# A change to a kernel

A Trainium2 kernel in raw Bass. Each change is traced through the code before it is run; then its result is given, and at the end why.

## The inputs

From the reference program:

~~~python
D_MODEL = 1024
BATCH = 1
SEQ = 256
DEPTH = 2
D_MIX = D_MODEL
HEAD_DIM = 64
M_WIDTH = D_MIX // 2
M_HEAD_DIM = 128
M_HEADS = M_WIDTH // M_HEAD_DIM
M_CHUNK = 64
CONV_W = 4
B_WIDTH = D_MIX // 4
B_HEADS = B_WIDTH // HEAD_DIM
MOBA_BLOCK = 256
MOBA_TOPK = 3
N_WIDTH = D_MIX // 4
N_HEADS = N_WIDTH // HEAD_DIM
CMP_LEN = 32
CMP_STRIDE = 16
CMP_HIDDEN = 128
SEL_BLOCK = 64
SEL_TOPK = 16
WINDOW = 512
Q_BLOCK = 64
D_FF = 4 * D_MODEL
ROPE_THETA = 500000.0
ROT_DIM = HEAD_DIM // 4
NORM_EPS = 1e-6
NEG = -1e30
BIG = 1e9
SPLITS = ((M_WIDTH,) * 4 + (M_HEADS, M_HEADS)
          + (B_WIDTH,) * 3
          + (N_WIDTH,) + (HEAD_DIM,) * 6
          + (3 * N_HEADS,))
D_IN = sum(SPLITS)
SPLIT_POINTS = tuple(int(v) for v in np.cumsum(SPLITS)[:-1])
CHUNK = 64
Q_BLOCK_2 = 128
N_HEADS_DIFF = 4
DIFF_V_DIM = 2 * HEAD_DIM
N_HEADS_SB = 8
N_HEADS_FOX = 8
W_DIFF = N_HEADS_DIFF * DIFF_V_DIM
W_SB = N_HEADS_SB * HEAD_DIM
W_FOX = N_HEADS_FOX * HEAD_DIM
def setup_inputs(seed=0):
    out = dict(first_inputs(seed))
    for name, value in second_inputs(seed + 1).items():
        if name != "x":
            out[name + "_2"] = value
    return out
def setup_inputs(seed=0):
    import zlib
    import numpy as np
    out = dict(_drawn_inputs(seed))
    spreads = {}
    factors = {'m_norm': 4.388,
     'moba_qk_norm': 8.0,
     'nsa_q_norm': 8.0,
     'nsa_k_norm': 8.0,
     'cmp_pe': 8.0,
     'diff_subln_2': 7.181,
     'pre_norm_2': 2.988,
     'post_norm_2': 4.612}
    for name, (base, spread) in spreads.items():
        noise = np.random.default_rng([zlib.crc32(name.encode()), seed]).standard_normal(out[name].shape)
        drawn = base * np.exp(spread * noise) if base else spread * noise
        out[name] = __import__('jax').numpy.asarray(drawn.astype(out[name].dtype))
    for name, factor in factors.items():
        out[name] = (out[name] * factor).astype(out[name].dtype)
    return out
~~~

## The kernel

This version passes the check below. Parts that the changes do not touch are left out, as marked.

~~~python
from contextlib import ExitStack
import numpy as np
import concourse.bass as bass
from concourse import mybir
F32 = mybir.dt.float32
F32R = mybir.dt.float32r
BF16 = mybir.dt.bfloat16
ALU = mybir.AluOpType
ACT = mybir.ActivationFunctionType
AX = mybir.AxisListType
LOG_EXP = "natural_log_exp_and_others"
P = 128
T = 256
NT = T // P
D = 1024
KD = D // P
L = 2
HD = 64
EPS = 1e-6
# ... lines 20 to 22 left out
MH = 4
NC_CMP = 15
# ... lines 25 to 74 left out
def hybrid_blocks(nc, x, w_in, b_if, conv_qk, m_norm, moba_qk_norm, nsa_q_norm, nsa_k_norm, cmp_pe,
# ... lines 76 to 96 left out
    def step(*key):
        steps.append(key)
# ... lines 99 to 160 left out
    def single(bank, *key):
        use(key, bank)
        step(*key)
    for l in range(L):
# ... lines 165 to 178 left out
                        head_steps(("att1", l), h, stage, 4)
        def m_scores(h, b):
            single(b, "mlstm", l, "S", h)
        def m_values(h, b):
            single(b, "mlstm", l, "O", h)
        for bp, j in enumerate(PROJ1):
            for q in range(4):
# ... lines 186 to 211 left out
                if p == 12:
                    single(0, "turn", l, 4)
                    single(4, "turn", l, 0)
                    single(5, "turn", l, 1)
                    step("vec_b", l, 0)
                    step("m_exp", l, 0)
                if p == 13:
                    step("vec_b", l, 1)
                    single(1, "m_rows", l, 1)
                if p == 14:
                    step("vec_b", l, 2)
# ... lines 223 to 256 stand in the diff
                    m_scores(1, 2)
                    m_values(0, 5)
# ... lines 259 to 264 stand in the diff
                    step("conv_silu", l)
        for p, f in enumerate((4, 5, 6, 7, 0), 28):
# ... lines 267 to 282 stand in the diff
            for i in range(2):
                use(("ff1", l, t, i), 4 + 2 * (t % 2) + i)
# ... lines 285 to 373 left out
    with ExitStack() as ctx:
        def sb(name, shape, dt=F32):
            return ctx.enter_context(nc.sbuf_tensor(name, shape, dt))
        def sem(name):
            return ctx.enter_context(nc.semaphore(name))
        bank = [ctx.enter_context(nc.psum_tensor(f"bank{b}", [P, 512], F32)) for b in range(8)]
# ... lines 380 to 391 left out
        mix = sb("mix", [P, NT, KMIX2 * P])
        gain = sb("gain", [P, D])
        arena = sb("arena", [P, ARENA])
# ... lines 395 to 412 left out
        blocks = sb("blocks", [P, 32 * NC_CMP + 32 - NC_CMP])
# ... lines 414 to 417 left out
        vc_diag = sb("vc_diag", [P, 4, HD])
        p_cmp = sb("p_cmp", [P, NT, 4, 32])
# ... lines 420 to 438 left out
        def part(lo, *shape):
            return shaped(arena[:, lo:lo + int(np.prod(shape))], shape)
# ... lines 441 to 444 left out
        half_neg = few(8)
        v_ss, v_ms, v_r, v_t = few(NT, NVEC), few(NT, NVEC), few(NT, NVEC), few(NT, NVEC)
        gif, g_e, g_lf, g_F, g_a, m_tok, e_m, m_den = (few(NT, 8) for _ in range(8))
# ... lines 448 to 453 left out
        h_ss, h_ms, h_rs = few(NT, MH), few(NT, MH), few(NT, MH)
        lam, y_ss = few(4), few(4)
        r_diag = part(6144, NT, P)
        rest = part(0, NT, RESTW)
        squares = part(2856, NT, NVEC, HD)
        conv_in = part(2856, KD, T + 3)
        h_num = part(2856, NT, MH, 129)
        m_probs = part(3888, 2, 384)
        p_cmpT = part(4928, NT, P)
        cmp_homes = [xn[:, 0, :].rearrange("p (b c) -> p b c", b=2), xn[:, 1, :].rearrange("p (b c) -> p b c", b=2),
                     mix[:, :, D:D + 512], gain[:, :].rearrange("p (b c) -> p b c", b=2)]
        def cmp_weights(v, a):
            return cmp_homes[2 * v + a // 8][:, a % 8 // 4, a % 4 * P:(a % 4 + 1) * P]
        intra = part(5672, MH, 384)
        o_gate = part(7208, NT, MH, P)
        v_aug = part(8232, NT, MH, 130)
        m_qk = xn[:, :, :].rearrange("p i (c t) -> p (i c) t", t=T)
        u_hi = [exact(f"u_hi{b}", arena_at, 2048 * b, 4, T) for b in range(2)]
        u_lo = [exact(f"u_lo{b}", arena_at, 2048 * b + 1024, 4, T) for b in range(2)]
        u_full = part(4096, 2, 512)
        relu = part(5120, 2, 512)
        mixT1_hi = [exact(f"mixT1_hi{g}", arena_at, lo, 4, T) for g, lo in enumerate((2856, 0))]
        mixT1_lo = [exact(f"mixT1_lo{g}", arena_at, lo, 4, T) for g, lo in enumerate((3880, 1440))]
        values = part(0, 3, NT, 512)
# ... lines 478 to 491 left out
        raw_arrived = [sem(f"raw_arrived{s}") for s in range(SLOTS)]
        unit_done = sem("unit_done")
        hi_ready = sem("hi_ready")
        lo_ready = {"vector": sem("lo_ready_vector"), "pool": sem("lo_ready_pool")}
        x_loaded = [sem(f"x_loaded{h}") for h in range(2)]
        prm_rows_loaded, post_loaded = sem("prm_rows_loaded"), sem("post_loaded")
# ... lines 498 to 504 stand in the diff
        half_neg_set = sem("half_neg_set")
        out_stored = sem("out_stored")
        vector_step, scalar_step, pool_step = sem("vector_step"), sem("scalar_step"), sem("pool_step")
        x_tile_ready, sumsq_ready, rstd_ready, xn_ready = sem("x_tile_ready"), sem("sumsq_ready"), sem("rstd_ready"), sem("xn_ready")
        turned_hi = sem("turned_hi")
        gate_abs, gate_log = sem("gate_abs"), sem("gate_log")
# ... lines 511 to 526 stand in the diff
        stick_log = sem("stick_log")
        y_sumsq, y_ms, y_rstd = sem("y_sumsq"), sem("y_ms"), sem("y_rstd")
        def filled(eng, key):
            eng.wait_ge(bank_filled[bank_of[key]], nth[key] + 1)
        def drained(eng, key):
            eng.wait_ge(bank_freed[bank_of[key]], nth[key] + 1)
# ... lines 533 to 541 left out
        def heads_of(kind, l):
            def pair(t, p, h):
# ... lines 544 to 625 left out
        def _(pe):
# ... lines 627 to 701 left out
            def turn(key, src, chunks):
# ... lines 703 to 706 left out
            def even_odd_tokens(l, key):
                for i in range(NT):
                    drained(pe, ("proj", 0, l, 6, i))
# ... lines 710 to 723 left out
            def head_inputs(kind, l, stage, h):
                both = range(NT)
                inputs = {
                    ("att1", "S", 0): [("turn", l, 0), ("turn", l, 1)],
                    ("att1", "S", 4): [("turn", l, 2), ("turn", l, 3)],
                    ("att1", "V", 0): [("proj", 0, l, j, i) for j in (5, 6) for i in both],
                    ("diff", "S", 0): [("turn2", l, u) for u in range(4)],
                    ("diff", "V", 0): [("proj", 1, l, 2, i) for i in both],
                    ("stick", "Z", 0): [("proj", 1, l, j, i) for j in (4, 5) for i in both],
                    ("stick", "V", 0): [("proj", 1, l, 6, i) for i in both],
                    ("fox", "S", 0): [("proj", 1, l, j, i) for j in (8, 9) for i in both],
                    ("fox", "V", 0): [("proj", 1, l, 10, i) for i in both]}
# ... lines 736 to 742 stand in the diff
                last = "bias" if kind == "fox" else "scores"
                blocks = ((0, 0), (P, 1))
                for lo, i in blocks:
                    cols = (i + 1) * P
                    for c, (key, q, k, *_) in enumerate(pair):
# ... lines 748 to 774 left out
            def head_stage(kind, l, stage, h):
# ... lines 776 to 792 left out
                else:
                    g, r = divmod(h, GROUPS[kind])
                    last = kind == "diff" or r == GROUPS[kind] - 1
                    drained(pe, (*name, "T", h))
# ... lines 797 to 817 left out
            for l in range(L):
                n0 = 2 * l
                for s in timeline[0][l]:
# ... lines 821 to 830 left out
                    elif kind == "params":
# ... lines 832 to 835 left out
                    elif kind == "gate_sum":
                        pe.wait_ge(const_loaded, 16)
# ... lines 838 to 844 stand in the diff
                        close(mm, s)
                    elif kind == "turn":
# ... lines 847 to 850 left out
                        turn(s, vec[:, :, :, :].rearrange("p i s d -> p i (s d)"),
# ... lines 852 to 867 left out
                    elif kind == "cmp":
# ... lines 869 to 875 stand in the diff
                            g, at_col = 32 * (a % 4), NC_CMP * (16 * v + a)
                            mm = pe.matmul(ps[g:g + 32, v * P:(v + 1) * P], blocks[:, at_col:at_col + 32], cmp_weights(v, a),
# ... lines 878 to 880 left out
                    elif kind == "hidden":
                        ps = open_bank(s)
                        drained(pe, ("hidden_parts", l))
# ... lines 884 to 886 left out
                        close(mm, s)
# ... lines 888 to 894 stand in the diff
                        close(mm, s)
                    elif kind == "cmp_kT":
# ... lines 897 to 900 left out
                    elif kind == "cmp_s":
                        if s[2]:
                            continue
                        drained(pe, ("turn", l, 5))
                        drained(pe, ("cmp_kT", l))
# ... lines 906 to 921 left out
                    elif kind == "cmp_o":
                        drained(pe, ("cmp_pT", l))
# ... lines 924 to 936 left out
                    elif kind == "mlstm":
                        h = s[3]
                        drained(pe, ("mlstm", l, "S", h))
                        if h == 0:
                            drained(pe, ("proj", 0, l, 2, 0))
                            drained(pe, ("proj", 0, l, 2, 1))
# ... lines 943 to 947 left out
                    elif kind == "att1":
# ... lines 949 to 955 stand in the diff
                        if f % 2 == 0:
                            drained(pe, ("mix_turn", 0, l, f // 2))
                        finish_unit(out_unit_products(s, ("out", 0, l), mixT1_hi[f // 4][:, f % 4, :], mixT1_lo[f // 4][:, f % 4, :],
                                                      f == 4), s)
                    elif kind == "tail" and s[1] == "out":
                        drained(pe, ("mix_turn", 0, l, 1))
# ... lines 962 to 975 left out
            for l in range(L):
                for s in timeline[1][l]:
# ... lines 978 to 999 left out
                    elif kind == "turn2":
                        pe.wait_ge(vec_ready, 2 * L + l + 1)
# ... lines 1002 to 1016 left out
                    elif kind == "stick" and s[2] == "V":
# ... lines 1018 to 1020 left out
                        drained(pe, ("stick", l, "R", h))
# ... lines 1022 to 1027 left out
                        if r == 3:
                            close(mm, ("stick", l, "O", g))
                    elif kind == "mix_turn":
                        _, _, _, g, i = s
# ... lines 1032 to 1038 stand in the diff
                        if f % 4 == 0:
                            for i in range(NT):
                                drained(pe, ("mix_turn", 1, l, f // 4, i))
# ... lines 1042 to 1047 left out
        def _(act):
            step = [0]
            n_split = [0]
            def link(ins):
                step[0] += 1
                ins.then_inc(scalar_step, 1)
                act.wait_ge(scalar_step, step[0])
            def free(ins, key):
                ins.then_inc(bank_freed[bank_of[key]], 1)
                drained(act, key)
# ... lines 1058 to 1072 left out
            def turned(key, dst):
                ps = src(key)
                act.activation(dst, ps[:, :].rearrange("p (c t) -> p c t", c=dst.shape[1]), ACT.Copy).then_inc(turned_hi, 1)
# ... lines 1076 to 1114 left out
            for l in range(L):
                for s in timeline[0][l]:
# ... lines 1117 to 1170 left out
                    elif kind == "turn" and s[2] != 4:
                        u = s[2]
                        free(act.activation(vecT[:, 2 * u:2 * u + 2, :], src(s)[:, :].rearrange("p (c t) -> p c t", c=2), ACT.Copy), s)
                    elif kind == "conv_silu":
                        act.wait_ge(conv_done, 8 * (l + 1))
                        act.activation(m_qk, m_qk, ACT.Silu).then_inc(conv_silu, 1)
# ... lines 1177 to 1186 stand in the diff
                        load_gain(2 * l + 1)
                    elif kind == "hidden":
                        ps = src(s)
                        act.activation(hid[:, 0, :, 0:NC_CMP], ps[:, 0:32].rearrange("p (v c) -> p v c", c=16)[:, :, 0:NC_CMP],
                                       ACT.Exp, scale=-1.0).then_inc(hid_exp, 1)
                    elif kind == "cmp_kT":
                        free(act.activation(kcT[:, :], src(s)[:, 0:NC_CMP], ACT.Copy), s)
                    elif kind == "cmp_soft":
                        act.wait_ge(cmp_shifted, l + 1)
                        act.activation(p_cmp[:, :, :, 0:NC_CMP], p_cmp[:, :, :, 0:NC_CMP], ACT.Exp, scale=SCALE).then_inc(cmp_exp, 1)
                    elif kind == "cmp_pT":
                        free(act.activation(p_cmpT[:, :, :], src(s)[:, 0:T].rearrange("p (i t) -> p i t", i=NT), ACT.Copy), s)
                    elif kind == "mlstm" and s[2] == "O":
# ... lines 1200 to 1202 left out
                        for i in range(NT):
                            ins = act.activation(sq_out[:, :], ps[:, 129 * i:129 * i + P], ACT.Square,
# ... lines 1205 to 1286 left out
        def _(pool):
            step = [0]
            n_split = [0]
            def link(ins):
                step[0] += 1
                ins.then_inc(pool_step, 1)
                pool.wait_ge(pool_step, step[0])
# ... lines 1294 to 1302 left out
            def row_rstd(n):
                for i in range(NT):
                    pool.wait_ge(sumsq_ready, NT * n + i + 1)
                    r = rstd[:, n, i:i + 1]
                    link(pool.tensor_scalar(ms[:, n, i:i + 1], ss[:, n, i:i + 1], 1.0 / D, EPS, ALU.mult, ALU.add))
                    ins = pool.tensor_tensor(r, ms[:, n, i:i + 1], half_neg[:, 0:1], ALU.pow)
                    if n < 2 * L and n % 2:
                        link(ins)
                        ins = pool.tensor_tensor(r, r, r, ALU.mult)
                    ins.then_inc(rstd_ready, 1)
            pool.memset(masks[:, :], 1.0).then_inc(warm_set, 1)
# ... lines 1314 to 1319 stand in the diff
                    if s in unit_no:
                        split_to(unit_no[s] + AHEAD)
# ... lines 1322 to 1325 left out
                    elif kind == "m_exp":
                        u = s[2]
                        pool.wait_ge(intra_exp, 2 * l + u + 1)
# ... lines 1329 to 1331 left out
                        for h in (2 * u, 2 * u + 1):
                            link(pool.tensor_tensor(intra[:, h, 0:P], intra[:, h, 0:P], le, ALU.mult))
                            pool.tensor_tensor(intra[:, h, 2 * P:3 * P], intra[:, h, 2 * P:3 * P], le, ALU.mult).then_inc(intra_masked, 1)
                    elif kind == "cmp_kv":
                        pool.wait_ge(kc_ms, l + 1)
                        pool.tensor_tensor(kc_s[0:NC_CMP, 2:3], kc_s[0:NC_CMP, 1:2], half_neg[0:NC_CMP, 0:1], ALU.pow).then_inc(kc_rstd, 1)
                    elif kind == "evac" and s[3] == 3:
                        for i in range(NT):
                            drained(pool, ("proj", 0, l, 3, i))
                            if l == 0 and i == 0:
# ... lines 1342 to 1351 stand in the diff
                    if s in unit_no:
                        split_to(unit_no[s] + AHEAD)
                    elif kind == "proj_tile":
                        split_to(unit_no["proj", 1, l, 0, 2] + s[3])
# ... lines 1356 to 1362 stand in the diff
                        link(pool.tensor_tensor(y_diff, y_diff, h_rs.unsqueeze(3).broadcast_to([P, NT, MH, P]), ALU.mult))
# ... lines 1364 to 1367 left out
                        for i in range(NT):
                            link(pool.tensor_tensor(y_diff[:, i], y_diff[:, i], sg.unsqueeze(1).broadcast_to([P, MH, P]), ALU.mult))
                        pool.tensor_tensor(mix[:, :, 0:512].rearrange("p i (h d) -> p i h d", d=P), y_diff,
                                           gates[:, :, 0, :].rearrange("p i (h d) -> p i h d", d=P), ALU.mult).then_inc(diff_mixed, 1)
                    elif kind == "post_norm":
                        i = s[2]
                        pool.wait_ge(y_ms, NT * s[1] + i + 1)
                        pool.tensor_tensor(y_rs[:, i:i + 1], y_mean[:, i:i + 1], half_neg[:, 0:1], ALU.pow).then_inc(y_rstd, 1)
        @block.vector
        def _(dve):
# ... lines 1378 to 1380 left out
            def link(ins):
                step[0] += 1
                ins.then_inc(vector_step, 1)
                dve.wait_ge(vector_step, step[0])
            def free(ins, key):
                ins.then_inc(bank_freed[bank_of[key]], 1)
                drained(dve, key)
# ... lines 1388 to 1400 left out
            def tt(out, a, b, op):
                link(dve.tensor_tensor(out, a, b, op))
            def signal(sem_):
                dve.tensor_copy(flag[:, 0:1], flag[:, 1:2]).then_inc(sem_, 1)
# ... lines 1405 to 1432 left out
            def factor_diag(n):
                dve.wait_ge(rstd_ready, NT * n + NT)
                for i in range(NT):
                    ins = dve.tensor_scalar(r_diag[:, i, :], ident, rstd[:, n, i:i + 1], None, ALU.mult)
# ... lines 1437 to 1440 left out
            def rope(s0, s1):
# ... lines 1442 to 1452 left out
                dve.tensor_tensor(b, t[2], t[3], ALU.add).then_inc(vec_ready, 1)
            def row_max(name, h, mask):
                key, n = (*name, "S", h), nth_head(*name, h)
                ps, dst, mx = src(key), probs[:, h % 3, :], row_mx[:, h % 2, :]
# ... lines 1457 to 1468 left out
            for l in range(L):
# ... lines 1470 to 1474 left out
                def mean_squares(v0, v1, idx):
                    dve.wait_ge(squared, idx)
                    link(dve.tensor_reduce(v_ss[:, :, v0:v1], squares[:, :, v0:v1, :], AX.X, ALU.add))
                    dve.tensor_scalar(v_ms[:, :, v0:v1], v_ss[:, :, v0:v1], 1.0 / HD, EPS, ALU.mult, ALU.add).then_inc(vec_ms, 1)
# ... lines 1479 to 1485 left out
                def epilogue1(g):
# ... lines 1487 to 1491 left out
                    dst = mix[:, :, lo:lo + 256].rearrange("p i (h d) -> p h i d", d=HD)
                    if g:
                        tt(row_inv, row_inv, n_gate[:, :, 4 * g:4 * g + 4].rearrange("p i h -> p h i"), ALU.mult)
# ... lines 1495 to 1506 stand in the diff
                        split_to(unit_no[s] + AHEAD)
# ... lines 1508 to 1511 left out
                    elif kind == "r_row":
# ... lines 1513 to 1528 stand in the diff
                                               ff_hi[:, :, :, :].rearrange("p l k c -> p (l k c)").bitcast(F32), ALU.subtract))
                    elif kind == "gate_log":
                        for i in range(NT):
                            drained(dve, ("proj", 0, l, 4, i))
# ... lines 1533 to 1535 left out
                        tt(gif, rest[:, :, 0:8], bif[:, l, :].unsqueeze(1).broadcast_to([P, NT, 8]), ALU.add)
# ... lines 1537 to 1540 left out
                        dve.tensor_tensor(lf, lf, e, ALU.subtract).then_inc(logf_ready, 1)
                    elif kind == "gate_sum":
# ... lines 1543 to 1549 stand in the diff
                        link(dve.tensor_scalar(rows[0:4, 1, :], rows[0:4, 0, :], -1.0, None, ALU.mult))
                        if l == 0:
                            dve.wait_ge(rows_cleared, 1)
# ... lines 1553 to 1566 left out
                    elif kind == "vec_b":
# ... lines 1568 to 1577 left out
                            link(dve.tensor_copy(vec[:, :, 15, :], vec[:, :, 14, :]))
                        elif s[2] == 3:
# ... lines 1580 to 1585 stand in the diff
                            ins = dve.tensor_tensor(blocksT[:, :, 8 * r:8 * r + 8, :], t[:, :, :, r:r + NC_CMP],
                                                    pe_cols[:, :, 8 * r:8 * r + 8].unsqueeze(3).broadcast_to([P, 2, 8, NC_CMP]), ALU.add)
                            if r:
# ... lines 1589 to 1599 stand in the diff
                            ps = src(s)[:, c * T:(c + 1) * T]
                            link(dve.tensor_scalar(intra[:, h, 0:T], ps, g_a[:, 0, h:h + 1], 0.0, ALU.add, ALU.min))
                            ins = dve.tensor_scalar(intra[:, h, T:T + P], ps[:, P:T], g_a[:, 1, h:h + 1], 0.0, ALU.add, ALU.min)
                            if c == 1:
# ... lines 1604 to 1610 stand in the diff
                        link(dve.reciprocal(n_gate, n_gate))
                    elif kind == "evac" and s[3] in FEATURE1:
                        if s[3] == 0:
                            drained(dve, ("r_row", 2 * l))
# ... lines 1615 to 1620 left out
                    elif kind == "conv":
# ... lines 1622 to 1626 left out
                        for tap in range(1, 4):
                            ins = dve.scalar_tensor_tensor(acc, conv_in[:, c, tap:tap + T], conv_col(l, tap, c), acc,
                                                           ALU.mult, ALU.add)
                            if tap == 3:
                                ins.then_inc(conv_done, 1)
                            else:
                                link(ins)
                    elif kind == "hidden":
                        ps = src(s)
                        dve.wait_ge(hid_exp, l + 1)
                        link(dve.tensor_scalar(hid[:, 0, :, 0:NC_CMP], hid[:, 0, :, 0:NC_CMP], 1.0, None, ALU.add))
# ... lines 1638 to 1644 stand in the diff
                        for h in range(4):
                            ins = dve.tensor_copy(vc_diag[32 * h:32 * h + NC_CMP, h, :], ps[0:NC_CMP, HD:2 * HD])
                            if h < 3:
                                link(ins)
                            else:
                                free(ins, s)
                        tt(kc_n[:, 1, :], kc_n[:, 0, :], kc_n[:, 0, :], ALU.mult)
                        link(dve.tensor_reduce(kc_s[0:NC_CMP, 0:1], kc_n[:, 1, :], AX.X, ALU.add))
                        dve.tensor_scalar(kc_s[0:NC_CMP, 1:2], kc_s[0:NC_CMP, 0:1], 1.0 / HD, EPS, ALU.mult, ALU.add).then_inc(kc_ms, 1)
# ... lines 1654 to 1663 left out
                    elif kind == "cmp_soft":
# ... lines 1665 to 1667 left out
                        dve.tensor_tensor(pc, pc, c_mx.unsqueeze(3).broadcast_to([P, NT, 4, NC_CMP]), ALU.subtract).then_inc(cmp_shifted, 1)
# ... lines 1669 to 1673 left out
                        dve.tensor_tensor(pc, pc, seen_.unsqueeze(2).broadcast_to([P, NT, 4, NC_CMP]), ALU.mult).then_inc(cmp_ready, 1)
                    elif kind == "cmp_o":
                        dst = mix[:, :, 768:1024]
                        free(dve.tensor_tensor(dst, dst, src(s)[:, :].rearrange("p (i c) -> p i c", i=NT), ALU.add), s)
                    elif kind == "mlstm" and s[2] == "S":
                        h = s[3]
                        ps = src(s)
                        dve.wait_ge(intra_masked, MH * l + h + 1)
                        free(dve.scalar_tensor_tensor(m_probs[:, h % 2, :], ps[:, 0:384], M_SCALE, intra[:, h, :],
                                                      ALU.mult, ALU.mult), s)
                    elif kind == "att1":
                        if s[2] == "S":
# ... lines 1686 to 1711 stand in the diff
                    elif kind == "square":
                        t = s[2]
                        for i in range(2):
                            n = 16 * l + 2 * t + i
                            split_to(at_unit[("ff1", l, t, i)] + AHEAD - 1)
                            drained(dve, ("ff1", l, t, i))
# ... lines 1718 to 1723 left out
            for l in range(L):
                def combine_diff(g):
                    first, second = probs[:, (2 * g) % 3, :], probs[:, (2 * g + 1) % 3, :]
                    inv, factor = row_inv[:, 0:2, :], row_inv[:, 2, :]
# ... lines 1728 to 1732 left out
                    dve.scalar_tensor_tensor(first[:, P:3 * P], second[:, P:3 * P], factor[:, 1:2], first[:, P:3 * P],
                                             ALU.mult, ALU.add).then_inc(diff_weights, 1)
                def epilogue_diff(g):
# ... lines 1736 to 1741 left out
                    if g == 3:
                        dve.tensor_scalar(h_ms, h_ss, 1.0 / P, EPS, ALU.mult, ALU.add).then_inc(h_ms_ready, 1)
                def gated(name, p, g, weights):
                    ov = src(name)[:, :].rearrange("p (h i d) -> p h i d", h=4, i=NT)
                    lo = 512 * p + 256 * g
                    dst = mix[:, :, lo:lo + 256].rearrange("p i (h d) -> p h i d", d=HD)
                    gate = gates[:, :, p, 256 * g:256 * g + 256].rearrange("p i (h d) -> p h i d", d=HD)
                    if g == 0:
                        for i in range(NT):
# ... lines 1751 to 1764 stand in the diff
                    kind = s[0]
                    if s in unit_no:
# ... lines 1767 to 1773 left out
                    elif kind == "evac" and s[3] in FEATURE2:
                        if s[3] == 4:
                            drained(dve, ("r_row", 4 + l))
# ... lines 1777 to 1782 left out
                    elif kind == "forget_f":
                        drained(dve, ("r_row", 4 + l))
                        free(dve.tensor_tensor(rows[0:8, 2, :], src(s)[0:8, 0:T], r_row[0:8, :], ALU.mult), s)
                        link(dve.tensor_scalar(rows[0:8, 2, :], rows[0:8, 2, :], f_bias[:, l:l + 1], None, ALU.add))
                    elif kind == "forget_log":
                        f, e = rows[0:8, 2, :], rows[0:8, 1, :]
                        dve.scalar_tensor_tensor(e, f, -1.0, f, ALU.mult, ALU.min).then_inc(gate_abs, 1)
                        dve.wait_ge(gate_log, L + l + 1)
# ... lines 1791 to 1795 left out
                        for at_row in (32, 96):
                            ins = dve.tensor_tensor(row_stack[at_row:at_row + 8, :], rows[0:8, 0, :],
# ... lines 1798 to 1800 left out
                            else:
                                ins.then_inc(a_ready, 1)
# ... lines 1803 to 1805 left out
                        dve.tensor_reduce(lam[:, 0:2], prod, AX.X, ALU.add).then_inc(lam_dots, 1)
# ... lines 1807 to 1835 left out
                    elif kind == "post_norm":
# ... lines 1837 to 1843 left out
                        for half in range(2):
# ... lines 1845 to 1849 left out
                            ins = dve.tensor_tensor(x_sb[:, i, c], x_sb[:, i, c], o_tmp[:, :], ALU.add)
# ... lines 1851 to 1871 left out
~~~

## The check

Each version is built for the chip and then run in the instruction-level simulator with its race detector on. The run must end, and the outputs must be finite and agree with the reference within bounds. A version can fail by a data race, a semaphore race, a deadlock, NaN or inf, wrong values, a read of memory that it has not written, or a refusal by the build. The simulator fills memory that was never written with NaN and refuses most reads of bytes that still belong to an earlier tile.

## Change 1, to the kernel above

~~~diff
--- before.py
+++ after.py
@@ -223,34 +223,31 @@
                     step("m_exp", l, 1)
                 if p == 15:
                     step("vec_b", l, 3)
-                if p == 14:
+                if p == 13:
                     use(("hidden_parts", l), 0)
                     step("cmp", l, 0)
-                if p == 15:
+                if p == 14:
                     step("cmp", l, 1)
                     done(("hidden_parts", l))
                     step("hidden_parts", l)
                 if p == 16:
-                    single(3, "hidden", l)
+                    single(2, "hidden", l)
                 if p == 17:
                     single(3, "turn", l, 2)
-                    single(3, "turn", l, 3)
+                    single(2, "turn", l, 3)
                 if p == 18:
                     single(2, "cmp_kv", l)
                     single(3, "turn", l, 5)
-                if p == 19:
-                    single(3, "cmp_kT", l)
-                    if l == 0:
-                        step("ff_params")
                 if p == 20:
+                    single(1, "cmp_kT", l)
+                if p == 21:
+                    single(0, "mix_turn", 0, l, 2)
+                if p == 22:
                     single(0, "cmp_s", l, 0)
                     single(1, "cmp_s", l, 1)
                     step("cmp_soft", l)
-                if p == 21:
-                    single(0, "mix_turn", 0, l, 2)
-                if p == 24:
+                if p == 25:
                     single(3, "cmp_pT", l)
-                if p == 25:
                     m_scores(0, 2)
                 if p == 26:
                     single(3, "cmp_o", l)
@@ -259,6 +256,7 @@
                 if p == 27:
                     m_scores(2, 4)
                     m_values(1, 5)
+                    m_scores(3, 2)
                 for c in CONV_AT.get(p, ()):
                     step("conv", l, c)
                 if p == 23:
@@ -267,16 +265,19 @@
             out_unit(("out", 0, l), w_out[l], f, f == 4, False)
             heads1(p)
             if p == 28:
-                m_scores(3, 4)
                 m_values(2, 5)
+                step("mlstm_end", l, 0, 0)
+                m_values(3, 4)
             if p == 29:
                 single(6, "mix_turn", 0, l, 3)
-                m_values(3, 5)
-                step("mlstm_end", l, 0)
+                step("mlstm_end", l, 0, 1)
+                step("mlstm_end", l, 1, 0)
+                if l == 0:
+                    step("ff_params")
             if p == 30:
-                step("mlstm_end", l, 1)
+                single(7, "mix_turn", 0, l, 0)
+                step("mlstm_end", l, 1, 1)
             if p == 31:
-                single(7, "mix_turn", 0, l, 0)
                 single(5, "mix_turn", 0, l, 1)
         tail(("out", 0, l), w_out[l], (1, 2, 3), 2 * l + 1, (0, 2, 1, 3))
         def ff1(t):
@@ -498,7 +499,7 @@
         const_loaded, ident_loaded, gain_loaded = sem("const_loaded"), sem("ident_loaded"), sem("gain_loaded")
         bif_loaded, g_loaded, w2c_loaded, m_gain_loaded = sem("bif_loaded"), sem("g_loaded"), sem("w2c_loaded"), sem("m_gain_loaded")
         selector_loaded, second_loaded, warm_set = sem("selector_loaded"), sem("second_loaded"), sem("warm_set")
-        rows_cleared = sem("rows_cleared")
+        rows_cleared, pads_cleared = sem("rows_cleared"), sem("pads_cleared")
         first_gain = [sem(f"first_gain{h}") for h in range(2)]
         diag_ready = sem("diag_ready")
         cmp_loaded = [sem(f"cmp_loaded{n}") for n in range(4)]
@@ -511,16 +512,15 @@
         squared, vec_ms, vec_rstd, vec_ready = sem("squared"), sem("vec_ms"), sem("vec_rstd"), sem("vec_ready")
         logf_ready, a_ready, m_ready = sem("logf_ready"), sem("a_ready"), sem("m_ready")
         conv_done, conv_silu = sem("conv_done"), sem("conv_silu")
-        exponent_ready, intra_exp, intra_masked = sem("exponent_ready"), sem("intra_exp"), sem("intra_masked")
-        m_col_ready, stabilizer = sem("m_col_ready"), sem("stabilizer")
-        blocks_ready, hid_exp, hid_ready = sem("blocks_ready"), sem("hid_exp"), sem("hid_ready")
+        intra_exp, intra_masked = sem("intra_exp"), sem("intra_masked")
+        stabilizer, hid_exp = sem("stabilizer"), sem("hid_exp")
         kc_ms, kc_rstd, kc_ready = sem("kc_ms"), sem("kc_rstd"), sem("kc_ready")
         cmp_shifted, cmp_exp, cmp_ready = sem("cmp_shifted"), sem("cmp_exp"), sem("cmp_ready")
         nsa_exp, o_gained = sem("nsa_exp"), sem("o_gained")
         max_ready, exp_ready = sem("max_ready"), sem("exp_ready")
-        h_ms_ready, h_rstd_ready = sem("h_ms_ready"), sem("h_rstd_ready")
+        h_ms_ready, m_ms_ready, m_rstd_ready = sem("h_ms_ready"), sem("m_ms_ready"), sem("m_rstd_ready")
         diff_weights, diff_mixed = sem("diff_weights"), sem("diff_mixed")
-        mix_ready = sem("mix_ready")
+        nsa_mixed, mlstm_mixed, fox_mixed = sem("nsa_mixed"), sem("mlstm_mixed"), sem("fox_mixed")
         u_hi_ready, u_ready = sem("u_hi_ready"), sem("u_ready")
         sel_ready = sem("sel_ready")
         lam_dots, lam_exp = sem("lam_dots"), sem("lam_exp")
@@ -736,7 +736,7 @@
                 for key in inputs.get((kind, stage, h), []):
                     drained(pe, key)
                 if (kind, stage, h) == ("fox", "S", 0):
-                    pe.wait_ge(a_ready, L + l + 1)
+                    pe.wait_ge(a_ready, l + 1)
             def score_pair(kind, l, h):
                 pair = [((kind, l, "S", h + c), *heads_of(kind, l)[h + c]) for c in range(2)]
                 ps = [open_bank(key) for key, *_ in pair]
@@ -838,7 +838,7 @@
                         pe.wait_ge(logf_ready, l + 1)
                         running_sum(s, g_lf, 4)
                     elif kind == "gate_row":
-                        pe.wait_ge(a_ready, l + 1)
+                        drained(pe, ("gate_sum", l))
                         ps = open_bank(s)
                         for i in range(NT):
                             mm = pe.transpose(ps[0:4, i * P:(i + 1) * P], g_a[:, i, 0:4], ident)
@@ -869,7 +869,7 @@
                         v = s[2]
                         if v == 0:
                             ps = open_bank(("hidden_parts", l))
-                            pe.wait_ge(blocks_ready, l + 1)
+                            drained(pe, ("turn", l, 4))
                         for a in range(16):
                             if a % 8 == 0:
                                 pe.wait_ge(cmp_loaded[2 * v + a // 8], 32 * (l + 1))
@@ -888,7 +888,7 @@
                     elif kind == "cmp_kv":
                         ps = open_bank(s)
                         pe.wait_ge(w2c_loaded, 16)
-                        pe.wait_ge(hid_ready, l + 1)
+                        drained(pe, ("hidden", l))
                         for v in range(2):
                             mm = pe.matmul(ps[0:NC_CMP, v * HD:(v + 1) * HD], hid[:, 1, v, 0:NC_CMP], w2c[:, l, v, :],
                                            start=True, stop=True)
@@ -949,7 +949,12 @@
                         head_stage(kind, l, s[2], s[3])
                     elif kind == "mix_turn":
                         pair = s[3]
-                        pe.wait_ge(mix_ready, 3 * l + {2: 1, 3: 2, 0: 3, 1: 3}[pair])
+                        if pair == 2:
+                            drained(pe, ("att1", l, "O", 0))
+                        elif pair == 3:
+                            pe.wait_ge(nsa_mixed, l + 1)
+                        else:
+                            pe.wait_ge(mlstm_mixed, 2 * l + pair + 1)
                         turn(s, mix, [(2 * pair + c, i) for c in range(2) for i in range(NT)])
                     elif kind == "out":
                         f = s[4]
@@ -1032,7 +1037,10 @@
                         if g == 0:
                             pe.wait_ge(diff_mixed, l + 1)
                         else:
-                            pe.wait_ge(mix_ready, 3 * L + 2 * l + g)
+                            if g == 1:
+                                drained(pe, ("stick", l, "O", 1))
+                            else:
+                                pe.wait_ge(fox_mixed, l + 1)
                         turn(s, mix, [(4 * g + c, i) for c in range(4)])
                     elif kind == "out":
                         f = s[4]
@@ -1177,10 +1185,10 @@
                         act.preload_act_table_set(LOG_EXP)
                     elif kind == "m_exp":
                         if s[2] == 0:
-                            act.wait_ge(m_col_ready, l + 1)
+                            drained(act, ("m_col", l))
                             act.activation(e_m[:, :, 0:4], m_tok[:, :, 0:4], ACT.Exp).then_inc(stabilizer, 1)
                         u = s[2]
-                        act.wait_ge(exponent_ready, 2 * l + u + 1)
+                        drained(act, ("m_rows", l, u))
                         act.activation(intra[:, 2 * u:2 * u + 2, :], intra[:, 2 * u:2 * u + 2, :], ACT.Exp).then_inc(intra_exp, 1)
                     elif kind == "hidden_parts":
                         free(act.activation(hid_parts[:, :, :], src(s)[:, 0:T].rearrange("p (v e) -> p v e", v=2), ACT.Copy), s)
@@ -1314,6 +1322,9 @@
             pool.memset(half_neg, -0.5).then_inc(half_neg_set, 1)
             pool.wait_ge(half_neg_set, 1)
             pool.memset(row_stack[:, :].bitcast(F32), 0.0).then_inc(rows_cleared, 1)
+            pool.memset(vc_diag[:, :, :], 0.0).then_inc(pads_cleared, 1)
+            pool.memset(blocks[:, 32 * NC_CMP:], 0.0).then_inc(pads_cleared, 1)
+            pool.memset(p_cmp[:, :, :, :], 0.0).then_inc(pads_cleared, 1)
             for l in range(L):
                 for s in timeline[0][l]:
                     kind = s[0]
@@ -1342,10 +1353,11 @@
                                 pool.wait_ge(m_gain_loaded, 16)
                             pool.tensor_tensor(o_gate[:, i], o_gate[:, i], m_gain[:, l, :].rearrange("p (h d) -> p h d", d=P),
                                                ALU.mult).then_inc(o_gained, 1)
-                    elif kind == "mlstm_end" and s[2] == 0:
-                        pool.wait_ge(h_ms_ready, l + 1)
-                        pool.tensor_tensor(h_rs.rearrange("p a b -> p (a b)"), h_ms.rearrange("p a b -> p (a b)"), half_neg,
-                                           ALU.pow).then_inc(h_rstd_ready, 1)
+                    elif kind == "mlstm_end" and s[3] == 0:
+                        r = slice(2 * s[2], 2 * s[2] + 2)
+                        pool.wait_ge(m_ms_ready, 2 * l + s[2] + 1)
+                        pool.tensor_tensor(h_rs[:, :, r], h_ms[:, :, r], half_neg[:, 0:4].rearrange("p (a b) -> p a b", a=NT),
+                                           ALU.pow).then_inc(m_rstd_ready, 1)
             for l in range(L):
                 for s in timeline[1][l]:
                     kind = s[0]
@@ -1356,7 +1368,7 @@
                     if kind == "stats":
                         row_rstd(s[1])
                     elif s == ("diff", l, "V", 6):
-                        pool.wait_ge(h_ms_ready, L + l + 1)
+                        pool.wait_ge(h_ms_ready, l + 1)
                         for i in range(NT):
                             drained(pool, ("proj", 1, l, 3, i))
                         link(pool.tensor_tensor(h_rs.rearrange("p a b -> p (a b)"), h_ms.rearrange("p a b -> p (a b)"), half_neg, ALU.pow))
@@ -1495,12 +1507,10 @@
                     f = row_inv.unsqueeze(3).broadcast_to([P, 4, NT, HD])
                     if g < 2:
                         free(dve.tensor_tensor(dst, ov, f, ALU.mult), name)
-                        if g == 0:
-                            signal(mix_ready)
                         return
                     t = o_tmp[:, :].rearrange("p (h i d) -> p h i d", h=4, i=NT)
                     free(dve.tensor_tensor(t, ov, f, ALU.mult), name)
-                    dve.tensor_tensor(dst, dst, t, ALU.add).then_inc(mix_ready, 1)
+                    dve.tensor_tensor(dst, dst, t, ALU.add).then_inc(nsa_mixed, 1)
                 for s in timeline[0][l]:
                     kind = s[0]
                     if s in unit_no:
@@ -1513,16 +1523,12 @@
                         factor_diag(s[1])
                     elif kind == "to_norm":
                         residual(s[1:-2], s[-2], s[-1])
-                    elif kind == "params":
+                    elif kind == "ff_params":
                         dve.wait_ge(ident_loaded, 16)
                         dve.wait_ge(const_loaded, 16)
                         filled(dve, ("params",))
                         for n, c in enumerate((C_ID, C_STRICT)):
                             link(dve.tensor_copy(masks[:, n * P:(n + 1) * P], const[:, c:c + P]))
-                        link(dve.memset(vc_diag[:, :, :], 0.0))
-                        link(dve.memset(blocks[:, 32 * NC_CMP:], 0.0))
-                        link(dve.memset(p_cmp[:, :, :, :], 0.0))
-                    elif kind == "ff_params":
                         dve.wait_ge(second_loaded, 16 * SECOND_LOADS)
                         link(dve.tensor_copy(ff_hi[:, :, :, :].rearrange("p l k c -> p (l k c)"), ff_w[:, :]))
                         link(dve.tensor_tensor(ff_lo[:, :, :, :].rearrange("p l k c -> p (l k c)"), ff_w[:, :],
@@ -1543,7 +1549,6 @@
                         Fv = src(s)[:, 0:8].rearrange("p (i h) -> p i h", i=NT)
                         link(dve.tensor_copy(g_F[:, :, 0:4], Fv))
                         free(dve.tensor_tensor(g_a[:, :, 0:4], gif[:, :, 0:4], Fv, ALU.subtract), s)
-                        signal(a_ready)
                     elif kind == "gate_row":
                         free(dve.tensor_copy(rows[0:4, 2, :], src(s)[0:4, 0:T]), s)
                         link(dve.tensor_tensor_scan(rows[0:4, 0, :], rows[0:4, 2, :], rows[0:4, 2, :], 0.0, ALU.max, ALU.max))
@@ -1580,6 +1585,8 @@
                             rope(8, 16)
                     elif kind == "turn" and s[2] == 4:
                         drained(dve, ("params",))
+                        if l == 0:
+                            dve.wait_ge(pads_cleared, 3)
                         t = src(s)[:, 0:2 * P].rearrange("p (v c a) -> p v a c", v=2, a=8)
                         pe_cols = prm[:, 64 + 32 * l:96 + 32 * l].rearrange("p (v a) -> p v a", v=2)
                         for r in range(2):
@@ -1589,11 +1596,9 @@
                                 free(ins, s)
                             else:
                                 link(ins)
-                        signal(blocks_ready)
                     elif kind == "m_col":
                         free(dve.tensor_tensor(m_tok[:, :, 0:4], src(s)[:, 0:8].rearrange("p (i h) -> p i h", i=NT),
                                                g_F[:, :, 0:4], ALU.subtract), s)
-                        signal(m_col_ready)
                     elif kind == "m_rows":
                         for c in range(2):
                             h = 2 * s[2] + c
@@ -1604,7 +1609,6 @@
                                 free(ins, s)
                             else:
                                 link(ins)
-                        signal(exponent_ready)
                     elif kind == "evac" and s[3] == 6:
                         dve.wait_ge(nsa_exp, l + 1)
                         link(dve.tensor_scalar(n_gate, n_gate, 1.0, None, ALU.add))
@@ -1638,7 +1642,6 @@
                         link(dve.reciprocal(hid[:, 0, :, 0:NC_CMP], hid[:, 0, :, 0:NC_CMP]))
                         free(dve.tensor_tensor(hid[:, 1, :, 0:NC_CMP], hid[:, 0, :, 0:NC_CMP],
                                                ps[:, 0:32].rearrange("p (v c) -> p v c", c=16)[:, :, 0:NC_CMP], ALU.mult), s)
-                        signal(hid_ready)
                     elif kind == "cmp_kv":
                         ps = src(s)
                         link(dve.tensor_copy(kc_n[:, 0, :], ps[0:NC_CMP, 0:HD]))
@@ -1686,26 +1689,33 @@
                             row_max(("att1", l), s[3], C_CAUSAL)
                         elif s[2] == "V" and s[3] % 4 == 3:
                             epilogue1(s[3] // 4)
-                    elif kind == "mlstm_end" and s[2] == 0:
-                        for h in range(MH):
+                    elif kind == "mlstm_end" and s[3] == 0:
+                        r = slice(2 * s[2], 2 * s[2] + 2)
+                        for h in (2 * s[2], 2 * s[2] + 1):
                             drained(dve, ("mlstm", l, "O", h))
-                        dve.wait_ge(stabilizer, l + 1)
-                        den, d, inv = h_num[:, :, :, 128], m_den[:, :, 0:4], m_den[:, :, 4:8]
+                        if s[2] == 0:
+                            dve.wait_ge(stabilizer, l + 1)
+                        den, d, inv = h_num[:, :, r, 128], m_den[:, :, 2 * s[2]:2 * s[2] + 2], m_den[:, :, 4 + 2 * s[2]:6 + 2 * s[2]]
                         link(dve.scalar_tensor_tensor(d, den, -1.0, den, ALU.mult, ALU.max))
-                        tt(d, d, e_m[:, :, 0:4], ALU.max)
+                        tt(d, d, e_m[:, :, r], ALU.max)
                         link(dve.reciprocal(inv, d))
-                        tt(h_ms, h_ss, inv, ALU.mult)
-                        tt(h_ms, h_ms, inv, ALU.mult)
-                        dve.tensor_scalar(h_ms, h_ms, 1.0 / P, EPS, ALU.mult, ALU.add).then_inc(h_ms_ready, 1)
+                        tt(h_ms[:, :, r], h_ss[:, :, r], inv, ALU.mult)
+                        tt(h_ms[:, :, r], h_ms[:, :, r], inv, ALU.mult)
+                        dve.tensor_scalar(h_ms[:, :, r], h_ms[:, :, r], 1.0 / P, EPS, ALU.mult, ALU.add).then_inc(m_ms_ready, 1)
                     elif kind == "mlstm_end":
-                        inv = m_den[:, :, 4:8]
-                        dve.wait_ge(h_rstd_ready, l + 1)
-                        tt(inv, inv, h_rs, ALU.mult)
+                        r = slice(2 * s[2], 2 * s[2] + 2)
+                        inv = m_den[:, :, 4 + 2 * s[2]:6 + 2 * s[2]]
+                        dve.wait_ge(m_rstd_ready, 2 * l + s[2] + 1)
+                        tt(inv, inv, h_rs[:, :, r], ALU.mult)
                         dve.wait_ge(o_gained, NT * (l + 1))
-                        hn = h_num[:, :, :, 0:P]
-                        tt(hn, hn, inv.unsqueeze(3).broadcast_to([P, NT, MH, P]), ALU.mult)
-                        dve.tensor_tensor(mix[:, :, 0:512].rearrange("p i (h d) -> p i h d", d=P), hn, o_gate, ALU.mult)\
-                            .then_inc(mix_ready, 1)
+                        for h in (2 * s[2], 2 * s[2] + 1):
+                            for i in range(NT):
+                                ins = dve.scalar_tensor_tensor(mix[:, i, P * h:P * h + P], h_num[:, i, h, 0:P],
+                                                               m_den[:, i, 4 + h:5 + h], o_gate[:, i, h, :], ALU.mult, ALU.mult)
+                                if h % 2 and i:
+                                    ins.then_inc(mlstm_mixed, 1)
+                                else:
+                                    link(ins)
                     elif kind == "mix_turn":
                         g, c = divmod(2 * s[3], 4)
                         turned(s, mixT1_hi[g][:, c:c + 2, :], mixT1_lo[g][:, c:c + 2, :])
@@ -1751,14 +1761,12 @@
                             drained(dve, ("proj", 1, l, 4 * p + 3, i))
                     if weights is None:
                         free(dve.tensor_tensor(dst, ov, gate, ALU.mult), name)
-                        if g == 1:
-                            signal(mix_ready)
                         return
                     link(dve.reciprocal(row_inv, weights))
                     t = o_tmp[:, :].rearrange("p (h i d) -> p h i d", h=4, i=NT)
                     free(dve.tensor_tensor(t, ov, row_inv.unsqueeze(3).broadcast_to([P, 4, NT, HD]), ALU.mult), name)
                     if g == 1:
-                        dve.tensor_tensor(dst, t, gate, ALU.mult).then_inc(mix_ready, 1)
+                        dve.tensor_tensor(dst, t, gate, ALU.mult).then_inc(fox_mixed, 1)
                     else:
                         tt(dst, t, gate, ALU.mult)
                 for s in timeline[1][l]:
~~~

### Trace

1. Hunks in diff order.
 - Schedule: `cmp` goes to p 13/14. `hidden` and `turn 3` go to bank 2, and `cmp_kT` to bank 1 at p 20. `mix_turn 2` now precedes `cmp_s`. `m_scores(3, 2)` goes to p 27. `mlstm_end` splits into (half, phase). `ff_params` goes to p 29. `mix_turn 0` goes to p 30, before `mlstm_end 1 1`.
 - Semaphores: `exponent_ready`, `m_col_ready`, `blocks_ready`, `hid_ready`, `h_rstd_ready` and `mix_ready` go. `pads_cleared`, `m_ms_ready`, `m_rstd_ready`, `nsa_mixed`, `mlstm_mixed` and `fox_mixed` come.
 - `a_ready` and `h_ms_ready` counts drop to one per layer.
 - PE and ACT waits on removed semaphores become `drained(...)`.
 - GpSimd takes three pad memsets, and `mlstm_end` rstd by half.
 - Vector: the mask copies move into `ff_params`, and `mlstm_end` is rewritten by halves with `scalar_tensor_tensor` into `mix`.

2. Replaced waits. `gate_row` now waits `drained(pe, ("gate_sum", l))`; the increment sits on the instruction that writes `g_a`, so its completion covers the read. `m_col` and `hidden` likewise free on their writer. `m_rows` frees on c = 1's last write, after c = 0 and the first half were each linked. `cmp` waits on `turn 4`, freed at r = 1 with r = 0 linked. All five carry the data.

3. Counts. `a_ready` is now incremented only by `forget_log`, once per layer, so the fox wait of `l + 1` is 1, then 2. `h_ms_ready` is incremented only in `epilogue_diff` at g = 3, matching GpSimd's `l + 1`. `nsa_mixed` comes from the g = 2 path, once per layer. `mlstm_mixed` fires when `h % 2 and i`: h = 1, i = 1 in half 0 and h = 3, i = 1 in half 1. That is two per layer, matching `2 * l + pair + 1`.

4. Pads. GpSimd clears `vc_diag`, the last 17 columns of `blocks`, and `p_cmp`, each adding 1. Vector waits for 3 at `turn 4` of layer 0, ahead of its own `cmp_kv` and `cmp_soft` steps, and PE's `cmp` waits for `turn 4` to drain. Every later reader is therefore behind the memsets.

5. Does moving the mask copies leave an early reader, or take `ident_loaded` away from `factor_diag`? The lines that use `masks` on PE, and those before `factor_diag`, are left out, so this stays undecided. For `const`, PE waits `const_loaded` at `gate_sum`, and Vector's wait for that bank carries the order onward.

6. m_probs slots. S3 writes slot 1, last read by O1. At p 27 the PE order is S2, O1, S3. The Trainium skill's TensorE page says matmuls complete in program order, so S3's fill implies that O1 has finished reading. Bank 2 is reused behind S1's drain, and bank 4 (O3) behind S2's.

7. New operands. `m_den[:, i, 4 + h:5 + h]` is a [P, 1] scalar. `h_num`, `o_gate` and `mix` are SBUF, full 128 partitions. `half_neg[:, 0:4]` reshaped to (2, 2) matches `h_ms[:, :, r]`. Halves touch disjoint columns of `h_ms`, `h_rs` and `m_den`. The build has nothing to refuse in these lines.

8. Arena overlap: does `mix_turn 0` write bytes still wanted by half 1? `h_num = part(2856, NT, MH, 129)` covers 2856..3888:
 - i = 0: h0 2856..2985, h1 2985..3114, h2 3114..3243, h3 3243..3372.
 - i = 1: h0 starts at 3372, h2 at 3630, h3 is 3759..3888.
 
 `mixT1_hi[0]` starts at 2856 with 4 chunks of T = 256, and `mixT1_lo[0]` at 3880. For pair 0, `divmod(2 * s[3], 4)` gives g = 0, c = 0. The destinations are `mixT1_hi[0][:, 0:2]` = 2856..3368 and `mixT1_lo[0][:, 0:2]` = 3880..4392. The hi write therefore covers all of h2 and most of h3 for i = 0. The lo write covers columns 121..128 of h3 for i = 1.

9. The unit of the offsets needs checking. `u_hi` uses 2048 * b with `u_lo` 1024 further on and shape (4, 256), and `u_full = part(4096, ...)` follows. The offsets are thus the same 4-byte columns as `part`. The overlap is real.

10. Order before the change: `mlstm_end 1` at p 30 had finished all heads, and PE's pair 0 waited for `mix_ready` 3 * l + 3, after every read of `h_num`. Now PE waits only for `mlstm_mixed` >= 2 * l + 1, which for l = 0 is 1, raised by h = 1, i = 1 of half 0.

11. Vector's order from there is: `(0, 1)` ends and raises `mlstm_mixed` to 1. `(1, 0)` reads `den = h_num[:, :, 2:4, 128]`. The `mix_turn 0` evacuation comes next. Then `(1, 1)` reads `h_num[:, i, 2..3, 0:P]`. The `den` element for i = 0, h = 2 lies at 2856 + 258 + 128 = 3242, inside 2856..3368.

12. ACT side: `turned` issues `act.activation(dst, ...)` once PE has filled bank 7. PE fills it after `mlstm_mixed` reaches 1, and that increment precedes the `den` read of `(1, 0)`. Could another wait order them? `mix_turn 3` on bank 6 precedes `(0, 1)` on Vector, and attention heads are already finished there. The p 30 out unit's split is issued ahead, by `split_to(unit_no[s] + AHEAD)`. `m_ms_ready` goes only to GpSimd. ACT's own O2 and O3 work comes before `(1, 0)`, not after it. Nothing printed makes ACT's write wait for Vector's read at 3242.

13. For `(1, 1)` the order is fixed the wrong way. PE, ACT and Vector all meet `mix_turn 0` first, and Vector's evacuation follows ACT's hi write. Heads 2 and 3 for i = 0 would then find transposed mix values instead of numerators.

14. Remaining: stick's `drained(..., "O", 1)` uses the free on the `dst` write, and `fox_mixed` sits on the last fox write. `mix_turn 2` waits on the att1 O 0 epilogue's `dst` write. Each covers its columns.

15. Forecast: two faults share one cause, the early `mix_turn 0` over `h_num`. The fault of step 13 would appear only from `(1, 1)` on. The unordered ACT write against Vector's `den` read in step 12 needs no particular timing to count as a race and is met in layer 0, so a data race is expected first.

Verdict before the run: it fails with a data race (chance of passing: 3 in 100).

### Result

The version failed with a data race.

~~~text
RaceCondition: Single-core race (core 0)
WRITE(mixT1_hi0_53) without proper synchronization with prior op READ(arena) which is DVE instruction #254, but this WRITE is only synchronized with DVE instructions through #253.
Prior Instruction I-11100 : DVE TensorScalarPtr wait:S[bank_freed4]>=11 out=[dt.float32@small_set+340:[[512, 128], [8, 2], [1, 2]]] in=[dt.float32@arena_set+3242:[[10240, 128], [516, 2], [129, 2]], -1, dt.float32@arena_set+3242:[[10240, 128], [516, 2], [129, 2]]] op0=AluOpType.mult reverse0=False op1=AluOpType.max reverse1=False apply_transpose=False is_tensor_scalar_addr=False is_scalar_tensor_tensor=True is_tensor_tensor_scan=False negate_second_output=False  update:S[vector_step]++1
Current Instruction I-8623 : ACT Activation wait:S[bank_filled7]>=5 out=[dt.float32r@mixT1_hi0_53_set:[[1024, 128], [1, 512]]] in=[dt.float32@bank7_set:[[512, 128], [1, 512]], 0, 1, 0] func=ActivationFunctionType.Copy  update:S[turned_hi]++1
~~~

## Trying a fix

Step 12 found it: the message's READ at `arena_set+3242`, DVE instruction #254, is `(1, 0)`'s `den`; the `mixT1_hi0_53` WRITE is ACT's bank 7 copy. Pair 0 must follow `mlstm_end 1 1` in the schedule and wait for both halves; either alone is insufficient.

~~~diff
--- before.py
+++ after.py
@@ -276,6 +276,6 @@
                     step("ff_params")
             if p == 30:
+                step("mlstm_end", l, 1, 1)
                 single(7, "mix_turn", 0, l, 0)
-                step("mlstm_end", l, 1, 1)
             if p == 31:
                 single(5, "mix_turn", 0, l, 1)
@@ -955,5 +955,5 @@
                             pe.wait_ge(nsa_mixed, l + 1)
                         else:
-                            pe.wait_ge(mlstm_mixed, 2 * l + pair + 1)
+                            pe.wait_ge(mlstm_mixed, 2 * l + 2)
                         turn(s, mix, [(2 * pair + c, i) for c in range(2) for i in range(NT)])
                     elif kind == "out":
~~~

The second `mlstm_mixed` increment of a layer follows every read of `h_num`, so PE's fill, ACT's hi copy and Vector's lo write all come after them. Vector meets `(1, 1)` before the evacuation, so the larger count causes no deadlock. Bank 7 keeps its place among the other turns. What remains is a fault hidden so far, such as the moved mask copies meeting a left-out reader. Chance of passing: 82 in 100.

The patched version passed the check.

The run confirms that the swap and the larger count together pass; neither was run alone, and the patched version was not run on a chip. It cures the fault and keeps the halves, but gives up the overlap of `mix_turn 0` with half 1. Numerators kept outside the `mixT1` columns would be another place to mend. That Vector makes the lo write is likely: its `turned` body is left out.

## Why change 1 failed

The deciding rule is the one the race message states: a write to bytes that an earlier instruction reads has to be ordered after that read. Before the change the wait on `mix_ready` gave that order, since its third increment in a layer came after every read of `h_num`.

A run on a chip could go wrong: the Trainium skill's architecture page calls unsynchronised access to the same memory a real hazard. Chip behaviour was not run.

The trace in hindsight. Steps 8 to 12 decided it, and their overlap, early wait and column recount correctly. Step 1's line that PE and ACT waits on removed semaphores become `drained(...)` is too wide: PE's waits on `mix_ready` for pairs 3, 0 and 1 and for fox became waits on `nsa_mixed`, `mlstm_mixed` and `fox_mixed`.

Step 5 left the early `masks` readers open; the patched version keeps that placement, and its pass settles the doubt for the simulator only. Step 9 inferred the offset unit, since `exact` is left out; the message bears out the overlap. Step 11's "comes next" skips layer 0's `ff_params`, which the schedule puts between `(1, 0)` and the turn; the order of the reads and the turn that it draws holds. Step 12's split and attention remarks, and step 13's "Vector's evacuation follows ACT's hi write", rest on left-out bodies. Step 15's layer 0 is not named by the message.

Step 12, not step 13, found the race in the message. The second fault of step 13, half 1's numerators overwritten, was not reached. The patched version does not have it, because `mlstm_end 1 1` now stands before the turn and PE waits for both halves.

To carry over. When one completion wait is split so that a consumer starts after half the work, list what the consumer writes, by address in a shared arena, and check it against everything the other half has yet to read or write.
